# A change to a kernel

A Trainium2 kernel in raw Bass. Each change is traced through the code before it is run; then its result is given, and at the end why.

## The inputs

From the reference program:

~~~python
D_MODEL = 1024
BATCH = 1
SEQ = 512
DEPTH = 2
HEAD_DIM = 64
RET_HEADS = 8
DIL_HEADS = 8
SB_HEADS = D_MODEL // HEAD_DIM
RET_WIDTH = RET_HEADS * HEAD_DIM
DIL_WIDTH = DIL_HEADS * HEAD_DIM
SB_WIDTH = SB_HEADS * HEAD_DIM
HYB_IN = 4 * RET_WIDTH + 3 * DIL_WIDTH
D_FF = 2816
BLOCK = 128
RET_CHUNK = 128
RET_ROPE_THETA = 10000.0
ROPE_THETA = 500000.0
ROPE_DIM = HEAD_DIM // 4
DILATED_PATTERNS = ((128, 1), (512, 4), (2048, 16))
NORM_EPS = 1e-6
GN_EPS = 1e-5
N_EVEN = (DEPTH + 1) // 2
N_ODD = DEPTH // 2
MIX_WIDTH = D_MODEL
POOL_WIDTH = D_MODEL // 2
POOL_WINDOWS = (2, 4, 8, 16)
POOL_GROUPS = len(POOL_WINDOWS)
POOL_GC = POOL_WIDTH // POOL_GROUPS
NSA_HEADS = (MIX_WIDTH - POOL_WIDTH) // HEAD_DIM
KV_GROUPS = 2
HEADS_PER_GROUP = NSA_HEADS // KV_GROUPS
N_BRANCH = 3
CMP_LEN = 32
CMP_STRIDE = 16
SEL_LEN = 64
SEL_TOPN = 16
WINDOW = 512
Q_BLOCK = 128
D_FF_2 = 4 * D_MODEL
ROPE_THETA_2 = 10000.0
EPS = 1e-6
NEG = -1e30
FORCED_SCORE = 1e4
def setup_inputs(seed=0):
    out = dict(first_inputs(seed))
    for name, value in second_inputs(seed + 1).items():
        if name != "x":
            out[name + "_2"] = value
    return out
def setup_inputs(seed=0):
    import zlib
    import numpy as np
    out = dict(_drawn_inputs(seed))
    spreads = {}
    factors = {'ffn1_norm': 3.903,
     'ffn2_norm': 5.185,
     'ret_gn': 6.666,
     'final_norm': 2.67,
     'b_mod_2': 2.736,
     'norm1_2': 6.794,
     'q_norm_2': 8.0,
     'k_norm_2': 8.0}
    for name, (base, spread) in spreads.items():
        noise = np.random.default_rng([zlib.crc32(name.encode()), seed]).standard_normal(out[name].shape)
        drawn = base * np.exp(spread * noise) if base else spread * noise
        out[name] = __import__('jax').numpy.asarray(drawn.astype(out[name].dtype))
    for name, factor in factors.items():
        out[name] = (out[name] * factor).astype(out[name].dtype)
    return out
~~~

## The kernel

This version passes the check below. Parts that the changes do not touch are left out, as marked.

~~~python
from contextlib import ExitStack
import numpy as np
import concourse.bass as bass
from concourse import mybir
P = 128
SEQ = 512
D = 1024
KC = D // P
TB = SEQ // P
HD = 64
DEPTH = 2
D_FF = 2816
# ... lines 13 to 17 left out
N_CMP, CMP_LEN, CMP_STRIDE = 31, 32, 16
POOL_WINDOWS = (2, 4, 8, 16)
NEG = -1e30
EPS, GN_EPS = 1e-6, 1e-5
# ... lines 22 to 46 left out
class Cursor:
    def __init__(self):
        self.slab = 0
        self.proj = 0
# ... lines 51 to 61 left out
        self.late_split = None
# ... lines 63 to 65 left out
        self.rope = 0
        self.hn = 0
# ... lines 68 to 76 left out
        self.pool = 0
        self.base = 0
# ... lines 79 to 84 stand in the diff
        for i in range(lo, hi):
            step(i, i)
# ... lines 87 to 92 left out
def hybrid_stack_kernel(nc, A, out, stop=None):
    def slab_cols(w, c0, c1):
        return ("cols", w, c0, c1)
    phases = []
# ... lines 97 to 101 left out
    def wslice(name, l):
        return A[name][l]
    for l in range(L):
        ffn(3 * l, wslice("ffn1_w_in", l), wslice("ffn1_w_out", l))
        phases.append(("norm", 3 * l + 1, None, None))
        if l % 2 == 0:
            w = A["hyb_w_in"][0]
            def turn(*chunks, of):
# ... lines 110 to 139 left out
    for l in range(L):
        w = wslice("w_in_2", l)
        phases.append(("mods", l))
# ... lines 143 to 160 stand in the diff
            phases.append(("proj", "relu2", [("row", wslice("w_ff1_2", l), half * FF2_HALF * P)] * (FF2_HALF // 2)))
            phases.append(("outp", wslice("w_ff2_2", l), half * FF2_HALF, FF2_HALF // 2, ("mod", l, 5), "act"))
    if stop is not None:
        phases = phases[:stop]
    def slabs_of(ph):
        return {"proj": lambda: len(ph[2]), "outp": lambda: ph[3], "projT": lambda: len(ph[2]),
                "projV": lambda: len(ph[2]), "projG": lambda: 1, "nsa": lambda: 3, "dilated": lambda: 2, "stick": lambda: 6 if ph[1] == 0 else 2,
                "retention": lambda: len(ph[2])}.get(ph[0], lambda: 0)()
    N_SLABS = sum(slabs_of(ph) for ph in phases)
    last_slabs = max(i for i, ph in enumerate(phases) if slabs_of(ph))
    with ExitStack() as ctx:
# ... lines 172 to 195 left out
        nbuf = sb("nbuf", [P, 2, SEQ])
# ... lines 197 to 204 left out
        gates = sb("gates", [P, TB, 24])
# ... lines 206 to 208 left out
        scr = sb("scr", [P, 12, SEQ], F32, at=scr_at)
# ... lines 210 to 213 left out
        hn_r = act[:, 4:6].rearrange("p a t -> p (a t)").rearrange("p (w d) -> p w d", d=HD)
# ... lines 215 to 219 left out
        hid = sb("hid", [P, 2, 32])
        k_cmp = sb("k_cmp", [P, 2, 32])
        v_cmp = sb("v_cmp", [P, 2, 4 * HD])
        p_cmp = nbuf[:, :, :].rearrange("p a t -> p (a t)").rearrange("p (i h n) -> p i h n", i=TB, h=8)
        assert place[0] <= 229368, place[0]
        ps = ctx.enter_context(nc.psum_tensor("ps", [P, 8, SEQ], F32))
        mod_rows = nc.dram_tensor("mod_rows", (DEPTH * 6, D), F32, kind="Internal").ap()
        def C(name, lo=0, n=None):
            at, width = CONST_COLS[name]
            return consts[:, at + lo:at + (width if n is None else lo + n)]
        def PR(name, i, n=1):
            at, _ = PARAM_COLS[name]
            return params[:, at + i:at + i + n]
# ... lines 233 to 265 left out
        def part_hi(eng, i, part, parts):
            if part == 0:
                eng.wait_ge(w_loaded[i % 2], i * 16 + (32 - 16 * (i % 2)))
                eng.wait_ge(s["slab_used"], i - 1)
            cols = slice(part * SLAB // parts, (part + 1) * SLAB // parts)
            ins = eng.copy(w_hi[:, i % 2, cols], raw[:, i % 2, cols])
            if part == parts - 1:
                ins.then_inc(s["w_hi_done"], 1)
        def part_lo(eng, i, part, parts):
            if part == 0:
                eng.wait_ge(s["w_hi_done"], i + 1)
            cols = slice(part * SLAB // parts, (part + 1) * SLAB // parts)
            ins = eng.tensor_tensor(w_lo[:, i % 2, cols], raw[:, i % 2, cols], w_hi[:, i % 2, cols].bitcast(F32), ALU.subtract)
            if part == parts - 1:
                ins.then_inc(s["w_lo_done"], 1)
# ... lines 281 to 300 left out
        def keep_warm(pe, bank, n=1):
            for _ in range(n):
                pe.matmul(ps[:, bank], h_hi[:, 7, 0:P], h_hi[:, 7], start=True, stop=True)
# ... lines 304 to 362 left out
        def pe_proj(pe, c, n, kind):
# ... lines 364 to 371 left out
            def step(j, e):
                pe.wait_ge(s["w_lo_done"], j + (s0 + 1))
                if not isinstance(j, int) or q0 + j >= 2:
                    pe.wait_ge(s["evac_act"], j + (q0 - 1))
                    pe.wait_ge(s["evac_dve"], j + (q0 - 1))
                bank = 4 + 2 * ((q0 + e) % 2)
                if kind == "G":
# ... lines 379 to 382 left out
                                           start=(k == 0 and m == 0), stop=(k == KC - 1 and m == 2))
                    mm.then_inc(s["slab_used"], 1)
# ... lines 385 to 390 stand in the diff
                wbuf, hbuf = (w_hi, w_lo), (h_hi, h_lo)
                for t in range(TB):
# ... lines 393 to 402 left out
            lo = 0
            if q0 < 2:
                for j in range(2 - q0):
                    step(j, j)
                lo = 2 - q0
# ... lines 408 to 410 left out
        def dense_T(pe, c, n):
            for _ in range(n):
                pe.wait_ge(s["w_lo_done"], c.slab + 1)
                pe.wait_ge(s["evac_act"], c.proj - 1)
                pe.wait_ge(s["evac_dve"], c.proj - 1)
                bank = 4 + 2 * (c.proj % 2)
                wbuf, hbuf = (w_hi, w_lo), (h_hi, h_lo)
                for piece in range(2):
                    for k in range(KC):
                        at = k * 256 + piece * P
                        for m, (a, b) in enumerate(THREE):
                            mm = pe.matmul(ps[:, bank + piece], wbuf[a][:, c.slab % 2, at:at + P], hbuf[b][:, k],
                                           start=(k == 0 and m == 0), stop=(k == KC - 1 and m == 2))
                            if piece == 1 and k == KC - 1 and m == 2:
                                mm.then_inc(s["slab_used"], 1)
                                c.slab += 1
                                c.proj += 1
                            yield
# ... lines 429 to 460 left out
        def advance(fill, n):
            for _ in range(n):
                next(fill, None)
        def pe_out_half(pe, c, banks=(2, 3)):
            nb = len(banks)
            wbuf, hbuf = (w_hi, w_lo), (h_hi, h_lo)
            for d in range(KC):
# ... lines 468 to 473 left out
                for k in range(4):
                    at = k * SEQ + (d % 4) * P
                    for m, (a, b) in enumerate(THREE):
                        mm = pe.matmul(ps[:, banks[d % nb]], wbuf[a][:, c.slab % 2, at:at + P], hbuf[b][:, 4 + k],
                                       start=(k == 0 and m == 0), stop=(k == 3 and m == 2))
                        if k == 3 and m == 2:
                            mm.then_inc(s["slab_used" if d % 4 == 3 else "oq_mm"], 1)
# ... lines 481 to 486 stand in the diff
        def pe_outp(pe, c, n, after="act"):
# ... lines 488 to 547 left out
        def beside_proj(eng, c, n, last, step_work, split, a_split=None):
# ... lines 549 to 565 left out
        def a_split_hi(eng, c, j, e, ahead=0):
# ... lines 567 to 572 left out
        def a_split_lo(eng, c, j, e, ahead=0):
# ... lines 574 to 604 left out
        def pe_rope(pe, c, xs, rot):
            for i, (x, o) in enumerate(xs):
                n = c.rope + i
                if n >= 2:
                    pe.wait_ge(s["rope_sin"], n - 1)
                pe.matmul(o, C(rot), x, start=True, stop=True).then_inc(s["rope_rot"], 1)
            c.rope += len(xs)
        def dve_rope(eng, c, xs, cos, sin, tmp):
            for i, (x, o) in enumerate(xs):
                n, width = c.rope + i, x.shape[-1]
                deep = tmp.shape[1] == 4
                xc, xs_ = tmp[:, n % 2 if deep else 0, 0:width], tmp[:, 2 + n % 2 if deep else 1, 0:width]
                if n and not deep:
                    eng.wait_ge(s["rope_done"], n)
                eng.tensor_tensor(xc, x, C(cos, 0, width), ALU.mult).then_inc(s["rope_cos"], 1)
                eng.wait_ge(s["rope_rot"], n + 1)
                eng.tensor_tensor(xs_, o, C(sin, 0, width), ALU.mult).then_inc(s["rope_sin"], 1)
                eng.wait_ge(s["rope_cos"], n + 1)
                eng.wait_ge(s["rope_sin"], n + 1)
                eng.tensor_tensor(x, xc, xs_, ALU.add).then_inc(s["rope_done"], 1)
            c.rope += len(xs)
        def hn_width(x):
            return [(b, min(P, x.shape[-1] - b * P)) for b in range((x.shape[-1] + P - 1) // P)]
        def pe_hn_sum(pe, c, sqs, col):
            c.hnsq += len(sqs)
            pe.wait_ge(s["hn_sq"], c.hnsq)
            for j, x in enumerate(sqs):
                for b, m in hn_width(x):
                    at = col + 8 * j + 2 * b
                    mm = pe.matmul(ps[0:m, 3, at:at + 2], x[:, b * P:b * P + m], C("head_cols"), start=True, stop=True)
            mm.then_inc(s["hn_sum"], 1)
        def act_hn_root(eng, c, m, w):
            c.hnb += 1
            eng.wait_ge(s["hn_ms"], c.hnb)
            eng.activation(hn_s[0:m, 1, 0:w], hn_s[0:m, 0, 0:w], ACT.Sqrt).then_inc(s["hn_rms"], 1)
        def dve_hn_factor(eng, c, m, w, col, upto=None, eps=EPS):
            c.hnb += 1
            ms, y, u = (hn_s[0:m, a, 0:w] for a in range(3))
            eng.wait_ge(s["hn_sum"], c.hnb if upto is None else upto)
            link(eng, eng.tensor_scalar(ms, ps[0:m, 3, col:col + w], eps, None, ALU.add), "hn_ms")
            eng.wait_ge(s["hn_rms"], c.hnb)
            link(eng, eng.reciprocal(y, y))
            link(eng, eng.tensor_tensor(u, ms, y, ALU.mult))
            link(eng, eng.tensor_tensor(u, u, y, ALU.mult))
            link(eng, eng.tensor_scalar(u, u, -0.5, 1.5, ALU.mult, ALU.add))
            r = gn_r if eps == GN_EPS else hn_r if m == P else hn_rk
            link(eng, eng.tensor_tensor(r[0:m, 0:w], y.unsqueeze(2).to_broadcast([m, w, HD]),
                                        u.unsqueeze(2).to_broadcast([m, w, HD]), ALU.mult), "hn_chain")
        def pe_hn_bcast(pe, c, x, o, r, j):
            for b, m in hn_width(x):
                at = 8 * j + 2 * b
                mm = pe.transpose(o[:, b * P:b * P + m], r[0:m, at:at + 2].rearrange("p h d -> p (h d)"),
                                  C("ident")[0:m, 0:m])
            mm.then_inc(s["hn_bcast"], 1)
        def dve_hn_scale(eng, c, x, o, gain):
            c.hn += 1
            eng.wait_ge(s["hn_bcast"], c.hn)
            eng.scalar_tensor_tensor(x, x, gain, o, ALU.mult, ALU.mult).then_inc(s["hn_done"], 1)
        def qk_rows(h):
            return slice((h % 2) * HD, (h % 2) * HD + HD)
        def att_unit(spec, i):
            hp, br = spec["pairs"][i // 4]
# ... lines 667 to 680 left out
        def pe_attention(pe, c, spec, pool=None):
            n = 4 * len(spec["pairs"])
            lo, per = spec["fill"]
            fill = pe_out_half(pe, c)
            for i in range(-1, n + 1):
                if i + 1 < n:
                    hp, br, I = att_unit(spec, i + 1)
                    a = c.att + i + 1
                    pe.wait_ge(s["att_max"], 2 * a)
                    for o in range(2):
                        h = 2 * hp + o
                        pe.matmul(ps[:, o, 0:(I + 1) * P], spec["q"](h)[:, I * P:(I + 1) * P],
                                  spec["k"](br, h)[:, 0:(I + 1) * P], start=True, stop=True).then_inc(s["att_s"], 1)
                if i >= 1 and i % 4 == 0:
# ... lines 695 to 697 left out
                    for I in range(TB):
                        mm = pe.transpose(ps[:, r_bank(ag), I * P:(I + 1) * P],
                                          rec_wide(c)[:, I].rearrange("p o d -> p (o d)"), C("ident"))
# ... lines 701 to 711 stand in the diff
                    hp, br, I = att_unit(spec, i - 1)
# ... lines 713 to 721 left out
                if 0 <= i < n:
                    I = att_unit(spec, i)[2]
                    a = c.att + i
                    pe.wait_ge(s["att_exp"], 2 * (a + 1))
                    for o in range(2):
                        for b in range(I + 1):
                            tr = pe.transpose(ps[:, 6 + o, b * P:(b + 1) * P], p_buf(a, o, SEQ)[:, b * P:(b + 1) * P],
                                              C("ident"))
                        tr.then_inc(s["att_t"], 1)
            c.att += n
            c.attg += n // 4
            c.yt += n // 4
# ... lines 734 to 740 stand in the diff
                    a, ag = c.att + i + 1, c.attg + (i + 1) // 4
# ... lines 742 to 748 left out
                if 0 <= i < n:
                    I = att_unit(spec, i)[2]
# ... lines 751 to 759 left out
                if i >= 0 and i % 4 == 3:
                    ag = c.attg + i // 4
                    eng.wait_ge(s["att_r"], ag + 1)
                    eng.copy(nbuf[:, ag % 2], ps[:, r_bank(ag)]).then_inc(s["att_rc"], 1)
# ... lines 764 to 773 left out
        def dve_attention(eng, c, spec, hook, gain):
            n = 4 * len(spec["pairs"])
            n_mm = c.oq // 4 * 3
            for i in range(n + 2):
                hook(i)
                if i < n:
                    I = att_unit(spec, i)[2]
# ... lines 781 to 786 left out
                        eng.tensor_tensor_reduce(p_buf(a, o, W), ps[:, o, 0:W], C(spec["mask"], SEQ - W, W),
                                                 -HD ** -0.5, -4 * NEG, ALU.add, ALU.min, p_top(a)[:, o:o + 1]
                                                 ).then_inc(s["att_max"], 1)
                if i >= 4 and i % 4 == 0:
# ... lines 791 to 798 left out
                    else:
                        gate = spec["gate"](*spec["pairs"][i // 4 - 1]).unsqueeze(3).to_broadcast([P, TB, 2, HD])
# ... lines 801 to 836 left out
        def link(eng, ins, also=None):
            name = "dve_chain" if eng is nc.vector or "Vector" in type(eng).__name__ else "act_chain"
            if also is not None:
                name = also
            links[name] = links.get(name, 0) + 1
            ins.then_inc(s[name], 1)
            eng.wait_ge(s[name], links[name])
        @block.sync
        def _(sp):
# ... lines 846 to 861 left out
            for pi, ph in enumerate(phases):
# ... lines 863 to 880 left out
                elif ph[0] in ("projT", "projV", "retention") or ph[:2] == ("stick", 0):
                    for col in ph[3] if ph[0] == "stick" else ph[2]:
                        def fill(dst, j):
# ... lines 884 to 887 left out
                elif ph[0] in ("nsa", "dilated") or ph[:2] == ("stick", 1):
                    if ph[0] == "nsa":
                        col = ph[2][0]
                        def fill(dst, j):
# ... lines 892 to 896 left out
                    for col in (0, SEQ):
                        def fill(dst, j):
# ... lines 899 to 902 left out
                elif ph[0] == "projG":
                    def fill(dst, j):
# ... lines 905 to 908 left out
                elif ph[0] == "rope" and not decays_asked:
                    decays_asked = True
                    sp.wait_ge(s["x_ready"], KC * sum(q[0] == "outp" for q in phases[:pi]))
                    sp.dma_start(scr[:, 0:8], A["decays"].rearrange("h p t -> p h t")).then_inc(s["dec_loaded"], 16)
                elif ph[0] == "nsa_pre" and ph[2] == 0:
                    l = ph[1]
                    before = phases[:pi]
                    sp.wait_ge(s["x_ready"], KC * sum(q[0] == "outp" for q in before))
# ... lines 917 to 921 left out
                    sp.wait_ge(s["h_lo_done"], KC * sum(q[0] == "norm" for q in before))
                    sp.dma_start(pool_w, A["pool_w_2"][l].rearrange("g c d -> c g d")).then_inc(s["cm_w"], 16)
            sp.wait_ge(s["x_ready"], KC * sum(ph[0] == "outp" for ph in phases))
# ... lines 925 to 931 left out
        dil_spec = {
# ... lines 933 to 935 left out
            "v": lambda br, h, b: ret_v[:, b, h * HD:(h + 1) * HD],
        }
        def nsa_k(br, h):
# ... lines 939 to 945 stand in the diff
            "v": lambda br, h, b: nsa_v[:, b, br * P + (h // 4) * HD:br * P + (h // 4) * HD + HD],
        }
        gates_T = act[0:24, 7]
# ... lines 949 to 953 left out
        def last_turn(c):
# ... lines 955 to 961 stand in the diff
        SB_W = 2 * SEQ + 2 * P
# ... lines 963 to 991 left out
        k_compressed = k_cmp[:, 0, 0:N_CMP]
# ... lines 993 to 995 left out
        def evac_projection(ph, i, bank, mine):
# ... lines 997 to 1002 left out
            two = slice(2 * mine, 2 * mine + 2)
            if ph[2][0] == 1536:
                return nsa_v[:, two], src
# ... lines 1006 to 1017 stand in the diff
                if ph[0] == "projG":
                    if mine == 0:
                        eng.copy(gates_T, ps[0:24, bank]).then_inc(s[name], 1)
# ... lines 1021 to 1023 left out
                elif not c.deferred:
                    dst, src = evac_projection(ph, i, bank, mine)
                    (eng.copy if mine == 0 else eng.tensor_copy)(dst, src).then_inc(s[name], 1)
                elif ph[0] in ("projT", "retention") and mine == 1:
                    eng.wait_ge(s["rstd_done"], c.norm)
                    for piece in range(2):
                        dst, src = evac_projection(ph, i, bank, piece)
                        scale = ph[4] if ph[0] == "projT" and ph[4] is not None and i < 2 else 1.0
                        ins = eng.scalar_tensor_tensor(dst, src, scale, rstd[:, :], ALU.mult, ALU.mult)
# ... lines 1033 to 1045 left out
        def wait_projections(eng, c):
            eng.wait_ge(s["evac_act"], c.proj)
            eng.wait_ge(s["evac_dve"], c.proj)
        @block.tensor
        def _(pe):
            c = Cursor()
            pe.wait_ge(s["in_loaded"], 32)
            for ph in phases:
# ... lines 1054 to 1090 left out
                    def mid(xs=last_turn(c), n=c.proj):
                        pe.wait_ge(s["evac_dve"], n)
                        pe_rope(pe, c, xs, "rot_dil")
# ... lines 1094 to 1148 left out
                elif ph[0] == "stick":
# ... lines 1150 to 1207 left out
                    for v in range(17):
                        if v + ahead < 16:
                            sb_z(v + ahead)
                        if v < 16:
# ... lines 1212 to 1224 left out
                            elif v >= 4:
                                advance(out_half, 4)
                        if v:
                            sb_o(v - 1)
# ... lines 1229 to 1237 stand in the diff
                    for I in range(TB):
                        for h in range(8):
                            straight = h % 2 == h // 4
                            at = I * P + (h // 2) * 32
# ... lines 1242 to 1248 stand in the diff
                            tr = pe.transpose(ps[:, 2 + g, I * P:(I + 1) * P],
                                              p_cmp[:, I, 4 * g:4 * g + 4].rearrange("p h n -> p (h n)"), C("ident"))
                        tr.then_inc(s["cb_t"], 1)
# ... lines 1252 to 1260 left out
                    def pool(g):
                        pe.wait_ge(s["pl_x"], 4 * l + g + 1)
                        if g >= 2:
                            pe.wait_ge(s["oq_lo"], 8 + 4 * l + g - 1)
                        pe.matmul(ps[:, 2 + g % 2], pool_w[:, g], act[:, 8 + g], start=True, stop=True
                                  ).then_inc(s["pl_mm"], 1)
# ... lines 1267 to 1330 stand in the diff
            c = Cursor()
            split_hi(eng, 0, 0)
            eng.wait_ge(s["in_loaded"], 32)
            eng.activation(c_act[:, :], PR("c", 0, KC), ACT.Silu).then_inc(s["mod_silu"], 1)
            c.pending_split = lambda: split_hi(eng, 1, 1)
            for pi, ph in enumerate(phases):
                last = pi == last_slabs
                if ph[0] == "norm":
                    n = c.norm
                    c.deferred = ph[2] is None
                    for i, k in enumerate(c.order):
                        if c.outs:
                            eng.wait_ge(s["x_ready"], KC * (c.outs - 1) + i + 1)
                        if c.deferred:
                            eng.mul(h_hi[:, k], xT[:, k], PR("norms", ph[1] * KC + k)).then_inc(s["h_hi_done"], 1)
                        eng.activation(act[:, i], xT[:, k], ACT.Square).then_inc(s["sq_done"], 1)
# ... lines 1347 to 1349 left out
                    parts = c.pending_split and not c.deferred
# ... lines 1351 to 1354 left out
                    eng.copy(rstd[:, :], ps[:, 1]).then_inc(s["sums_copied"], 1)
# ... lines 1356 to 1435 left out
                elif ph[0] == "stick":
# ... lines 1437 to 1470 left out
                    for v in range(16):
# ... lines 1472 to 1490 left out
                        else:
# ... lines 1492 to 1494 left out
                            if v in (2, 3):
                                for g in (2 * v - 4, 2 * v - 3):
                                    eng.copy(h_hi[:, 4 + g], act[:, g]).then_inc(s["oq_hi"], 1)
# ... lines 1498 to 1508 left out
                    c.sb += 16
# ... lines 1510 to 1520 stand in the diff
                    for j in range(2):
                        eng.wait_ge(s["cb_mix"], 4 * l + 3 + j)
# ... lines 1523 to 1532 stand in the diff
                    act_attention(eng, c, nsa_spec, hook)
                elif ph[0] == "nsa_pre":
                    l, step = ph[1:]
                    def squares(chunk):
                        eng.wait_ge(s["evac_act"], c.proj)
                        eng.wait_ge(s["evac_dve"], c.proj)
                        for i in range(2):
                            eng.activation(nbuf[:, i], act[:, chunk + i], ACT.Square).then_inc(s["hn_sq"], 1)
                    if step == 0:
# ... lines 1542 to 1571 stand in the diff
                                     k_cmp[g * HD:(g + 1) * HD, 0, 0:N_CMP]).then_inc(s["kd_copy"], 1)
        @block.gpsimd
        def _(eng):
# ... lines 1575 to 1577 left out
            for g in range(DEPTH * 6):
# ... lines 1579 to 1606 left out
                if part == 5:
# ... lines 1608 to 1612 left out
                    for half in range(2):
# ... lines 1614 to 1616 left out
                        ins = eng.tensor_tensor(gmod[:, l, half], gmod[:, l, half],
# ... lines 1618 to 1622 left out
            for pi, ph in enumerate(phases):
# ... lines 1624 to 1630 stand in the diff
                        eng.wait_ge(s["evac_dve"], n_proj - 1 + g // 2)
# ... lines 1632 to 1650 left out
        def _(eng):
            c = Cursor()
# ... lines 1653 to 1658 stand in the diff
                eng.wait_ge(s["ret_gate"], 1)
                eng.tensor_tensor(act[:, g], act[:, g], act[:, 16 + g], ALU.mult).then_inc(s["ret_y"], 1)
            for pi, ph in enumerate(phases):
                last = pi == last_slabs
                if ph[0] == "norm":
# ... lines 1664 to 1683 left out
                    parts = c.pending_split and not c.deferred
# ... lines 1685 to 1760 left out
                            eng.tensor_tensor(dst, st[:, 0:SEQ], st[:, SEQ:], ALU.mult).then_inc(s["evac_dve"], 1)
# ... lines 1762 to 1767 left out
                            eng.tensor_tensor(dst, st, st, ALU.mult).then_inc(s["evac_dve"], 1)
# ... lines 1769 to 1969 left out
                elif ph[0] == "nsa":
# ... lines 1971 to 1976 left out
                    mask = C("mask_cmp").rearrange("p (i n) -> p i n", i=TB)[:, :, 0:N_CMP].unsqueeze(2)
# ... lines 1978 to 1983 left out
                    link(eng, eng.tensor_reduce(blocks(mx), pc, AX, ALU.max))
                    link(eng, eng.tensor_scalar(mx, mx, -1e20, None, ALU.max))
                    for half in range(2):
# ... lines 1987 to 1994 stand in the diff
                    link(eng, eng.tensor_tensor(blocks(den), blocks(den),
# ... lines 1996 to 2001 stand in the diff
                    eng.wait_ge(s["cb_o"], 2 * (l + 1))
# ... lines 2003 to 2014 stand in the diff
                    def gain(d):
# ... lines 2016 to 2018 left out
                    eng.wait_ge(s["x_final"], KC)
# ... lines 2020 to 2026 stand in the diff
                            src = act[:, 16 + 3 * kv].rearrange("p (n j) -> p j n", j=CMP_STRIDE)
                            for a in range(2):
                                pe_ = PR("pe", (2 * l + kv) * CMP_LEN + a * CMP_STRIDE, CMP_STRIDE)
                                ins = eng.tensor_tensor(windows(kv)[:, a * CMP_STRIDE:(a + 1) * CMP_STRIDE],
                                                        src[:, :, a:a + N_CMP],
                                                        pe_.unsqueeze(2).to_broadcast([P, CMP_STRIDE, N_CMP]), ALU.add)
# ... lines 2033 to 2065 stand in the diff
                    if phases[pi + 1][0] != "dilated":
                        c.late_split()
# ... lines 2068 to 2167 left out
~~~

## The check

Each version is built for the chip and then run in the instruction-level simulator with its race detector on. The run must end, and the outputs must be finite and agree with the reference within bounds. A version can fail by a data race, a semaphore race, a deadlock, NaN or inf, wrong values, a read of memory that it has not written, or a refusal by the build. The simulator fills memory that was never written with NaN and refuses most reads of bytes that still belong to an earlier tile.

## Change 1, to the kernel above

~~~diff
--- before.py
+++ after.py
@@ -79,6 +79,7 @@
         self.mid = None
         self.oq = 0
         self.begun = 0
+        self.gates = 0
 def first_then_pairs(eng, lo, hi, step):
     pairs = (hi - lo) // 2
     if pairs < 2:
@@ -143,18 +144,16 @@
         phases.append(("norm", 7 + 2 * l, (l, 0), 6 if l == 0 else None))
         phases.append(("projT", w, [1024, 1280], 16, None))
         phases.append(("nsa_pre", l, 0))
+        phases.append(("projT", w, [512], 12, None))
+        phases.append(("nsa_pre", l, 1))
+        phases.append(("projT", w, [768], 14, None))
+        phases.append(("nsa_pre", l, 2))
         phases.append(("projG", w, [1792], l))
-        phases.append(("nsa_pre", l, 1))
-        phases.append(("projT", w, [512], 12, None))
-        phases.append(("nsa_pre", l, 2))
-        phases.append(("projT", w, [768], 14, None))
         phases.append(("nsa_pre", l, 3))
-        phases.append(("projV", w, [1536], 0))
+        phases.append(("projT", w, [0], 8, None))
         phases.append(("nsa_pre", l, 4))
-        phases.append(("projT", w, [0], 8, None))
-        phases.append(("nsa_pre", l, 5))
-        phases.append(("nsa_pre", l, 6))
-        phases.append(("nsa", l, [256], ("projT", w, [256], 10, None), wslice("w_out_2", l), ("mod", l, 2)))
+        phases.append(("projT", w, [256], 10, None))
+        phases.append(("nsa", l, [1536], ("projV", w, [1536], 0), wslice("w_out_2", l), ("mod", l, 2)))
         phases.append(("outp", wslice("w_out_2", l), 4, 2, ("mod", l, 2), "att"))
         phases.append(("norm", 8 + 2 * l, (l, 3), None))
         for half in range(2):
@@ -385,6 +384,9 @@
                     return
                 if kind == "T":
                     proj_piece_T(pe, s0 + e, bank, 0, False)
+                    if c.mid:
+                        c.mid()
+                        c.mid = None
                     proj_piece_T(pe, s0 + e, bank + 1, 1, True)
                     return
                 width = 256
@@ -481,6 +483,7 @@
                             c.slab += d % 4 == 3
                             c.oq += 1
                         yield
+        POOL_UNITS = (0, 1, 3, 4)
         def half_unit(spec, d):
             lo, per = spec["fill"]
             return lo + (12 * d + 11) // per
@@ -701,11 +704,8 @@
                     mm.then_inc(s["att_r"], 1)
                 if i == 0:
                     wait_projections(pe, c)
-                if pool and i < lo:
-                    if i < 4:
-                        keep_warm(pe, 2, 2)
-                    else:
-                        pool(i - 4)
+                if pool and i in POOL_UNITS:
+                    pool(POOL_UNITS.index(i))
                 if lo <= i < n:
                     advance(fill, per)
                 if i >= 1:
@@ -734,7 +734,8 @@
         def act_attention(eng, c, spec, hook):
             n = 4 * len(spec["pairs"])
             parts = spec["parts"]
-            eng.preload_act_table_set("exp_and_others")
+            if spec["gate"] is None:
+                eng.preload_act_table_set("exp_and_others")
             for i in range(-1, n + 1):
                 if i + 1 < n:
                     I = att_unit(spec, i + 1)[2]
@@ -939,7 +940,7 @@
             straight = h % 2 == h // 4
             return act[qk_rows(h), (17 + br) if straight else (16 + 3 * br)]
         nsa_spec = {
-            "pairs": [(hp, br) for hp in range(4) for br in range(2)], "y": 4, "mask": "mask_causal", "fill": (8, 4), "parts": 4,
+            "pairs": [(hp, br) for hp in range(4) for br in range(2)], "y": 4, "mask": "mask_causal", "fill": (7, 4), "parts": 4,
             "q": lambda h: act[qk_rows(h), 12 + h // 2],
             "gate": lambda hp, br: gates[:, :, :].rearrange("p i (h b) -> p i h b", b=3)[:, :, 2 * hp:2 * hp + 2, br + 1],
             "k": nsa_k,
@@ -955,7 +956,7 @@
             bank = 4 + 2 * ((c.proj - 1) % 2)
             return [(act[:, 20 + a], ps[:, bank + a]) for a in range(2)]
         def cmp_values(g):
-            return ps[0:N_CMP, 2, 128:128 + HD] if g == 0 else ps[0:N_CMP, 3, 64:64 + HD]
+            return ps[0:N_CMP, 2, 128:128 + HD] if g == 0 else ps[0:N_CMP, 0, 64:64 + HD]
         rope_tmp = scr[:, 8:12]
         sb_scr = scr[:, :, :].rearrange("p a t -> p (a t)")
         sb_at = {0: 0, 1: SEQ, 3: SEQ + 3 * P, 2: 2 * SEQ}
@@ -1006,12 +1007,14 @@
             v = ret_v if ph[2][0] in (1024, 3072, 3328) else head_v
             i += ph[3]
             return v[:, two, 256 * i:256 * i + 256], src
-        STEPS = ("rope", "group_norm", "turn", "nsa_pre")
+        STEPS = ("rope", "group_norm", "turn", "nsa_pre", "nsa")
         def beside_projection(eng, c, ph, last, split, mine, name, next_ph=None, only=None):
             for i in range(len(ph[2])) if only is None else [only]:
                 eng.wait_ge(s["slab_used"], c.slab + 1)
                 bank = 4 + 2 * (c.proj % 2)
-                if mine == 0 or i < len(ph[2]) - 1 or next_ph not in STEPS:
+                if split is None:
+                    pass
+                elif mine == 0 or i < len(ph[2]) - 1 or next_ph not in STEPS:
                     split(eng, c.slab + 2, c.slab)
                 else:
                     c.late_split = lambda n=c.slab: split(eng, n + 2, n)
@@ -1229,9 +1232,6 @@
                     c.sb += 16
                 elif ph[0] == "nsa":
                     l = ph[1]
-                    fill = dense_T(pe, c, 1)
-                    advance(fill, 24)
-                    wait_projections(pe, c)
                     pe.wait_ge(s["kd_copy"], 6 * (l + 1))
                     pe.wait_ge(s["rope_done"], c.rope)
                     pe.wait_ge(s["v_bd"], 8 * (l + 1))
@@ -1242,7 +1242,7 @@
                             mm = pe.matmul(ps[:, h % 2, at:at + N_CMP], act[qk_rows(h), 12 + h // 2, I * P:(I + 1) * P],
                                            k_cmp[qk_rows(h), 0 if straight else 1, 0:N_CMP], start=True, stop=True)
                     mm.then_inc(s["cb_s"], 1)
-                    advance(fill, 24)
+                    pe_proj(pe, c, 1, "V")
                     pe.wait_ge(s["cb_w"], l + 1)
                     for g in range(2):
                         for I in range(TB):
@@ -1267,64 +1267,71 @@
                     pe_attention(pe, c, nsa_spec, pool)
                 elif ph[0] == "nsa_pre":
                     l, step = ph[1:]
+                    h0, d0 = 2 + 4 * l, 4 + 7 * l
+                    def k_turn():
+                        pe.wait_ge(s["hn_done"], d0 + 7)
+                        pe_rope(pe, c, [(k_compressed, ps[:, 2, 0:N_CMP])], "rot")
+                    def q_late():
+                        pe.wait_ge(s["hn_chain"], h0 + 3)
+                        pe.wait_ge(s["v_bd"], 8 * (l + 1))
+                        for i in range(2):
+                            pe_hn_bcast(pe, c, act[:, 14 + i], ps[:, i], hn_r, i)
+                        pe_hn_sum(pe, c, [k_cmp[:, 1, 0:N_CMP]], 16)
                     if step == 1:
                         pe.wait_ge(s["x_final"], KC)
                         pe_hn_sum(pe, c, [nbuf[:, 0], nbuf[:, 1]], 0)
                         pe.wait_ge(s["cm_w"], 80 * (l + 1))
                         pe.wait_ge(s["cm_kp"], 2 * (l + 1))
                         w1 = scr[:, 4:12].rearrange("p a t -> p (a t)").rearrange("p (b l o) -> p b l o", b=2, l=CMP_LEN)
-                        gate_proj = c.proj
                         fill = dense_T(pe, c, 1)
                         c.begun = 1
                         for kv in range(2):
                             for j in range(CMP_LEN):
                                 if j % 8 == 0:
                                     advance(fill, 6)
-                                if kv == 0 and j == 16:
-                                    pe.wait_ge(s["evac_act"], gate_proj)
-                                    for b in range(TB):
-                                        tr = pe.transpose(ps[:, 1, b * 24:(b + 1) * 24], gates_T[:, b * P:(b + 1) * P],
-                                                          C("ident")[0:24, 0:24])
-                                    tr.then_inc(s["gate_t"], 1)
+                                if (kv, j) == (0, 16):
+                                    pe.wait_ge(s["hn_chain"], h0 + 1)
+                                    for i in range(2):
+                                        pe_hn_bcast(pe, c, act[:, 17 + i], ps[:, i], hn_r, i)
+                                    pe_hn_sum(pe, c, [nbuf[:, 0], nbuf[:, 1]], 0)
+                                elif (kv, j) == (0, 24):
+                                    pe.wait_ge(s["hn_done"], d0 + 2)
+                                    pe_rope(pe, c, [(act[:, 17 + i], ps[:, i]) for i in range(2)], "rot")
+                                elif (kv, j) == (1, 8):
+                                    pe.wait_ge(s["rope_sin"], c.rope)
+                                    pe.wait_ge(s["hn_chain"], h0 + 2)
+                                    for i in range(2):
+                                        pe_hn_bcast(pe, c, act[:, 12 + i], ps[:, i], hn_r, i)
+                                elif (kv, j) == (1, 24):
+                                    pe.wait_ge(s["hn_done"], d0 + 4)
+                                    pe_rope(pe, c, [(act[:, 12 + i], ps[:, i]) for i in range(2)], "rot")
                                 for g in range(2):
                                     r = slice(g * HD, g * HD + HD)
                                     mm = pe.matmul(ps[r, 2, 32 * kv:32 * kv + N_CMP], w1[r, kv, j], windows(kv)[r, j],
                                                    start=(j == 0), stop=(j == CMP_LEN - 1))
                             mm.then_inc(s["cm_h"], 1)
-                    elif step == 2:
-                        pe.wait_ge(s["hn_chain"], 2 + 4 * l + 1)
-                        pe.wait_ge(s["gate_sig"], l + 1)
-                        for i in range(2):
-                            pe_hn_bcast(pe, c, act[:, 17 + i], ps[:, i], hn_r, i)
+                    elif step == 3:
                         pe.wait_ge(s["cm_act"], 2 * (l + 1))
+                        pe.wait_ge(s["rope_sin"], c.rope)
                         for g in range(2):
                             r = slice(g * HD, g * HD + HD)
                             pe.matmul(ps[r, 2, 64:64 + N_CMP], w2[r, 0], hid[r, 0, 0:N_CMP], start=True, stop=True)
                             mm = pe.matmul(cmp_values(g), hid[r, 1, 0:N_CMP], w2[r, 1], start=True, stop=True)
                         mm.then_inc(s["cm_o"], 1)
-                    elif step == 3:
-                        pe.wait_ge(s["v_bd"], 8 * (l + 1))
                         pe_hn_sum(pe, c, [nbuf[:, 0], nbuf[:, 1]], 0)
-                        pe_hn_sum(pe, c, [k_cmp[:, 1, 0:N_CMP]], 16)
-                        pe.wait_ge(s["hn_done"], 4 + 7 * l + 2)
-                        pe_rope(pe, c, [(act[:, 17 + i], ps[:, i]) for i in range(2)], "rot")
+                        c.gates = c.proj
+                        c.mid = q_late
                     elif step == 4:
-                        pe.wait_ge(s["rope_sin"], c.rope)
-                        pe.wait_ge(s["hn_chain"], 2 + 4 * l + 3)
-                        for i in range(2):
-                            pe_hn_bcast(pe, c, act[:, 12 + i], ps[:, i], hn_r, i)
+                        pe.wait_ge(s["hn_done"], d0 + 6)
+                        pe_rope(pe, c, [(act[:, 14 + i], ps[:, i]) for i in range(2)], "rot")
+                        pe.wait_ge(s["hn_chain"], h0 + 4)
                         pe_hn_bcast(pe, c, k_compressed, ps[:, 2, 192:192 + N_CMP], hn_rk, 0)
-                        pe_hn_sum(pe, c, [nbuf[:, 0], nbuf[:, 1]], 0)
-                    elif step == 5:
-                        pe.wait_ge(s["hn_done"], 4 + 7 * l + 5)
-                        pe_rope(pe, c, [(act[:, 12 + i], ps[:, i]) for i in range(2)], "rot")
-                        pe.wait_ge(s["hn_chain"], 2 + 4 * l + 4)
-                        for i in range(2):
-                            pe_hn_bcast(pe, c, act[:, 14 + i], ps[:, 2 + i], hn_r, i)
-                    elif step == 6:
-                        pe.wait_ge(s["hn_done"], 4 + 7 * l + 7)
-                        pe_rope(pe, c, [(act[:, 14 + i], ps[:, i]) for i in range(2)]
-                                + [(k_compressed, ps[:, 2, 0:N_CMP])], "rot")
+                        pe.wait_ge(s["evac_act"], c.gates)
+                        for b in range(TB):
+                            tr = pe.transpose(ps[:, 3, 128 + b * 24:128 + (b + 1) * 24], gates_T[:, b * P:(b + 1) * P],
+                                              C("ident")[0:24, 0:24])
+                        tr.then_inc(s["gate_t"], 1)
+                        c.mid = k_turn
         @block.scalar
         def _(eng):
             act_e = nc.scalar
@@ -1510,11 +1517,12 @@
                 elif ph[0] == "nsa":
                     l = ph[1]
                     wait_projections(eng, c)
+                    eng.preload_act_table_set("exp_and_others")
                     for half in range(2):
                         eng.wait_ge(s["cb_sub"], 2 * l + half + 1)
                         p = p_cmp[:, 2 * half:2 * half + 2, :, 0:N_CMP]
                         eng.activation(p, p, ACT.Exp, scale=HD ** -0.5).then_inc(s["cb_exp"], 1)
-                    beside_projection(eng, c, ph[3], last, split_hi, 0, "evac_act")
+                    beside_projection(eng, c, ph[3], last, None, 0, "evac_act")
                     for g in range(2):
                         eng.wait_ge(s["cb_t"], 2 * l + g + 1)
                         eng.copy(scr[:, 4 + g], ps[:, 2 + g]).then_inc(s["cb_pt"], 1)
@@ -1523,10 +1531,12 @@
                         eng.copy(act[:, 6 + j], ps[:, 6 + j]).then_inc(s["cb_y"], 1)
                     c.base = 4
                     def hook(i):
-                        if 4 <= i < 8:
-                            g = i - 4
+                        if i in POOL_UNITS:
+                            g = POOL_UNITS.index(i)
                             eng.wait_ge(s["pl_mm"], 4 * l + g + 1)
                             eng.mul(h_hi[:, 4 + g], ps[:, 2 + g % 2], PR("pool_scale", 4 * l + g)).then_inc(s["oq_hi"], 1)
+                        elif 8 <= i < 12:
+                            part_hi(eng, c.slab + 1, i - 8, 4)
                         elif i == 20:
                             eng.wait_ge(s["att_y"], c.yt + 4)
                             a_split_hi(eng, c, 0, 0)
@@ -1542,30 +1552,29 @@
                         squares(17)
                     elif step == 1:
                         act_hn_root(eng, c, P, 16)
-                        eng.wait_ge(s["cm_h"], 2 * (l + 1))
-                        for kv in range(2):
-                            eng.activation(hid[:, kv, 0:N_CMP], ps[:, 2, 32 * kv:32 * kv + N_CMP], ACT.Silu
-                                           ).then_inc(s["cm_act"], 1)
-                        eng.wait_ge(s["gate_t"], l + 1)
-                        eng.activation(gates[:, :, :], ps[:, 1, 0:TB * 24].rearrange("p (b n) -> p b n", b=TB), ACT.Sigmoid).then_inc(s["gate_sig"], 1)
-                    elif step == 2:
                         squares(12)
-                        eng.wait_ge(s["cm_o"], l + 1)
-                        eng.wait_ge(s["v_bd"], 8 * (l + 1))
-                        eng.copy(k_compressed, ps[:, 2, 64:64 + N_CMP]).then_inc(s["cm_k"], 1)
-                        eng.activation(k_cmp[:, 1, 0:N_CMP], ps[:, 2, 64:64 + N_CMP], ACT.Square).then_inc(s["hn_sq"], 1)
-                    elif step == 3:
                         act_hn_root(eng, c, P, 16)
-                        act_hn_root(eng, c, N_CMP, 2)
-                        squares(14)
-                    elif step == 4:
                         eng.wait_ge(s["rope_done"], 16 + 7 * l + 2)
                         for i, ch in enumerate((17, 18)):
                             for g in range(2):
                                 eng.copy(act[(1 - g) * HD:(2 - g) * HD, 16 + 3 * i], act[g * HD:(g + 1) * HD, ch]
                                          ).then_inc(s["kd_copy"], 1)
+                    elif step == 2:
+                        eng.wait_ge(s["cm_h"], 2 * (l + 1))
+                        for kv in range(2):
+                            eng.activation(hid[:, kv, 0:N_CMP], ps[:, 2, 32 * kv:32 * kv + N_CMP], ACT.Silu
+                                           ).then_inc(s["cm_act"], 1)
+                        squares(14)
+                    elif step == 3:
                         act_hn_root(eng, c, P, 16)
-                    elif step == 6:
+                        eng.wait_ge(s["cm_o"], l + 1)
+                        eng.wait_ge(s["v_bd"], 8 * (l + 1))
+                        eng.copy(k_compressed, ps[:, 2, 64:64 + N_CMP]).then_inc(s["cm_k"], 1)
+                        eng.activation(k_cmp[:, 1, 0:N_CMP], ps[:, 2, 64:64 + N_CMP], ACT.Square).then_inc(s["hn_sq"], 1)
+                        act_hn_root(eng, c, N_CMP, 2)
+                    elif step == 4:
+                        eng.wait_ge(s["gate_t"], l + 1)
+                        eng.activation(gates[:, :, :], ps[:, 3, 128:128 + TB * 24].rearrange("p (b n) -> p b n", b=TB), ACT.Sigmoid).then_inc(s["gate_sig"], 1)
                         eng.wait_ge(s["rope_done"], 16 + 7 * (l + 1))
                         for g in range(2):
                             eng.copy(k_cmp[(1 - g) * HD:(2 - g) * HD, 1, 0:N_CMP],
@@ -1624,7 +1633,7 @@
                 if ph[0] != "nsa":
                     continue
                 l = ph[1]
-                n_proj = sum(1 if q[0] == "nsa" else slabs_of(q) for q in phases[:pi] if q[0] in ("proj", "projT", "projV", "projG", "nsa", "retention")) + 1
+                n_proj = sum(1 if q[0] == "nsa" else slabs_of(q) for q in phases[:pi] if q[0] in ("proj", "projT", "projV", "projG", "nsa", "retention"))
                 for g, win in enumerate(POOL_WINDOWS):
                     if g % 2 == 0:
                         eng.wait_ge(s["evac_act"], n_proj - 1 + g // 2)
@@ -1653,6 +1662,10 @@
             split_lo(eng, 0, 0)
             eng.wait_ge(s["in_loaded"], 32)
             c.pending_split = lambda: split_lo(eng, 1, 1)
+            def late():
+                if c.late_split:
+                    c.late_split()
+                c.late_split = None
             def scale(g, bank):
                 dve_hn_scale(eng, c, act[:, g], ps[:, bank], PR("ret_gn", g))
                 eng.wait_ge(s["hn_done"], c.hn)
@@ -1987,8 +2000,8 @@
                         h2 = slice(2 * half, 2 * half + 2)
                         eng.tensor_tensor(pc[:, h2], pc[:, h2], blocks(mx)[:, h2].unsqueeze(3).to_broadcast([P, 2, 8, N_CMP]),
                                           ALU.subtract).then_inc(s["cb_sub"], 1)
-                    beside_projection(eng, c, ph[3], last, split_lo, 1, "evac_dve")
                     eng.wait_ge(s["cb_exp"], 2 * (l + 1))
+                    eng.wait_ge(s["gate_sig"], l + 1)
                     link(eng, eng.tensor_reduce(blocks(den), pc, AX, ALU.add))
                     link(eng, eng.tensor_scalar(den, den, 1e-30, None, ALU.max))
                     link(eng, eng.reciprocal(den, den))
@@ -1996,6 +2009,8 @@
                                                 gates[:, :, :].rearrange("p i (h b) -> p i h b", b=3)[:, :, :, 0], ALU.mult))
                     eng.tensor_tensor(pc, pc, den.rearrange("p (i h) -> p i h", i=TB).unsqueeze(3).to_broadcast([P, TB, 8, N_CMP]),
                                       ALU.mult).then_inc(s["cb_w"], 1)
+                    late()
+                    beside_projection(eng, c, ph[3], last, None, 1, "evac_dve")
                     for j in range(2):
                         eng.wait_ge(s["cb_mix"], 4 * l + 1 + j)
                         eng.tensor_copy(act[:, 4 + j], ps[:, 4 + j]).then_inc(s["cb_o"], 1)
@@ -2003,12 +2018,14 @@
                     eng.wait_ge(s["cb_y"], 2 * (l + 1))
                     c.base = 4
                     def hook(i):
-                        if 6 <= i < 10:
-                            g = i - 6
+                        if i - 3 in POOL_UNITS:
+                            g = POOL_UNITS.index(i - 3)
                             eng.wait_ge(s["oq_hi"], 8 + 4 * l + g + 1)
                             eng.scalar_tensor_tensor(h_lo[:, 4 + g], ps[:, 2 + g % 2], PR("pool_scale", 4 * l + g),
                                                      h_hi[:, 4 + g].bitcast(F32), ALU.mult, ALU.subtract
                                                      ).then_inc(s["oq_lo"], 1)
+                        elif 12 <= i < 16:
+                            part_lo(eng, c.slab + 1, i - 12, 4)
                         elif i == 22:
                             eng.wait_ge(s["att_y"], c.yt + 4)
                             a_split_lo(eng, c, 0, 0)
@@ -2020,7 +2037,7 @@
                     dve_attention(eng, c, nsa_spec, hook, gain)
                 elif ph[0] == "nsa_pre":
                     l, step = ph[1:]
-                    tmp = scr[:, 4:8]
+                    tmp = act[:, 0:4]
                     if step == 0:
                         wait_projections(eng, c)
                         for kv in range(2):
@@ -2033,33 +2050,34 @@
                             ins.then_inc(s["cm_kp"], 1)
                     elif step == 1:
                         dve_hn_factor(eng, c, P, 16, 0)
-                        link(eng, eng.memset(v_cmp[:, :, :], 0.0))
-                    elif step == 2:
+                        late()
                         for i in range(2):
                             dve_hn_scale(eng, c, act[:, 17 + i], ps[:, i], PR("k_norm", 3 * l + 1 + i))
+                        dve_hn_factor(eng, c, P, 16, 0)
+                        eng.wait_ge(s["hn_done"], c.hn)
+                        dve_rope(eng, c, [(act[:, 17 + i], ps[:, i]) for i in range(2)], "cos", "sin", tmp)
+                        for i in range(2):
+                            dve_hn_scale(eng, c, act[:, 12 + i], ps[:, i], PR("q_norm", l))
+                        link(eng, eng.memset(v_cmp[:, :, :], 0.0))
+                        eng.wait_ge(s["hn_done"], c.hn)
+                        dve_rope(eng, c, [(act[:, 12 + i], ps[:, i]) for i in range(2)], "cos", "sin", tmp)
+                    elif step == 3:
                         eng.wait_ge(s["cm_o"], l + 1)
                         for g in range(2):
                             for h in range(4):
                                 eng.tensor_copy(v_cmp[32 * h:32 * h + N_CMP, g, h * HD:(h + 1) * HD], cmp_values(g)
                                                 ).then_inc(s["v_bd"], 1)
-                    elif step == 3:
-                        dve_hn_factor(eng, c, P, 16, 0, upto=2 + 4 * l + 3)
+                        dve_hn_factor(eng, c, P, 16, 0)
+                        late()
+                        for i in range(2):
+                            dve_hn_scale(eng, c, act[:, 14 + i], ps[:, i], PR("q_norm", l))
                         dve_hn_factor(eng, c, N_CMP, 2, 16)
-                        eng.wait_ge(s["hn_done"], c.hn)
-                        dve_rope(eng, c, [(act[:, 17 + i], ps[:, i]) for i in range(2)], "cos", "sin", tmp)
                     elif step == 4:
-                        for i in range(2):
-                            dve_hn_scale(eng, c, act[:, 12 + i], ps[:, i], PR("q_norm", l))
-                        dve_hn_scale(eng, c, k_compressed, ps[:, 2, 192:192 + N_CMP], PR("k_norm", 3 * l))
-                        dve_hn_factor(eng, c, P, 16, 0)
-                    elif step == 5:
-                        eng.wait_ge(s["hn_done"], c.hn)
-                        dve_rope(eng, c, [(act[:, 12 + i], ps[:, i]) for i in range(2)], "cos", "sin", tmp)
-                        for i in range(2):
-                            dve_hn_scale(eng, c, act[:, 14 + i], ps[:, 2 + i], PR("q_norm", l))
-                    elif step == 6:
                         eng.wait_ge(s["hn_done"], c.hn)
                         dve_rope(eng, c, [(act[:, 14 + i], ps[:, i]) for i in range(2)], "cos", "sin", tmp)
+                        dve_hn_scale(eng, c, k_compressed, ps[:, 2, 192:192 + N_CMP], PR("k_norm", 3 * l))
+                        late()
+                        eng.wait_ge(s["hn_done"], c.hn)
                         dve_rope(eng, c, [(k_compressed, ps[:, 2, 0:N_CMP])], "cos_cmp", "sin_cmp", tmp)
                         link(eng, eng.memset(p_cmp[:, :, :, N_CMP:], 0.0))
                 if c.late_split and ph[0] in STEPS and phases[pi + 1][0] not in STEPS:
~~~

### Trace

1. Hunks in order.
- Cursor gains `gates`.
- The phase list becomes projT[1024,1280], pre0, projT[512], pre1, projT[768], pre2, projG, pre3, projT[0], pre4, projT[256], nsa holding V[1536].
- `pe_proj` calls `c.mid` between the pieces of a T slab.
- `POOL_UNITS` (0,1,3,4) replaces units 4 to 7, and the fill starts at unit 7.
- The exp table preload moves for the gated spec.
- `cmp_values(1)` moves from bank 3 to bank 0.
- STEPS gains "nsa", and `split` may be None.
- PE nsa runs V after `cb_s`.
- The nsa_pre bodies on PE, ACT and DVE are reordered, with gate transposes in bank 3 from column 128.
- GpSimd's `n_proj` loses its +1.
- DVE gains `late()`, moves V evacuation after `cb_w`, and uses `act[:, 0:4]` as `tmp`.

2. Slab numbers for one l, taken locally: 1024=0, 1280=1, 512=2, 768=3, G=4, [0]=5, [256]=6, V=7, out=8,9. Is each low split issued before PE needs it? Evacuating slab n defers the split of n+2.
- Slab 3 is deferred at 1 and released at the end of pre0.
- Slab 4 is released by `late()` in pre1, and slab 5 at the end of pre2.
- Slab 6 is released in pre3, slab 7 in pre4, and slab 8 by `late()` in nsa.
- V passes None, so slab 9 comes from `part_hi(eng, c.slab + 1, ...)` with c.slab=8.
`part_hi` waits `slab_used` i-1=8, which is V's own use. `part_lo` waits `w_hi_done` 10. PE needs slab 9 after 48 matmuls at 4 per unit, which is unit 19; DVE's parts sit in hooks 12 to 15. The chain closes.

3. Head-norm counts, h0=2+4l and d0=4+7l. DVE factor order is 17/18, 12/13, 14/15, k_cmp. PE sums follow the same order: step 1 start, (0,16), step 3, `q_late`. ACT squares: 17 in step 0, 12 in step 1, 14 in step 2, k in step 3. `squares(12)` overwrites nbuf after `act_hn_root`, which waits `hn_ms`, which follows `hn_sum`. The `hn_done` targets +2, +4, +6, +7 match scales of 2, 2, 2, 1. Nothing is off by one.

4. Can PE step 1 stall for ever? `dense_T` for 768 waits evacuations at `c.proj - 1`, so only slab 1 must be out. At (0,16) PE needs `hn_chain` h0+1, whose ACT root runs at once. DVE's `late()` needs `w_hi_done` 5, which ACT gives during slab 2. At (0,24) `hn_done` d0+2 follows the broadcasts at (0,16). At (1,8) `rope_sin` follows the rope at (0,24), and h0+2 follows ACT's second root. At (1,24) d0+4 follows. ACT's wait for `rope_done` 16+7l+2 is met inside step 1. No cycle appears.

5. Is `hn_r` rewritten under a PE read? Factor 2 follows both scales of 17/18, each waiting `hn_bcast`. Factor 3 follows the scales of 12/13 likewise. The broadcasts of 14/15 wait `hn_chain` h0+3, and their scales precede the next factor.

6. Banks 0 and 1. The step 3 value matmul into bank 0 waits `rope_sin` c.rope, so DVE has read the rotated q. `q_late` waits `v_bd` 8(l+1) before writing bank 0 again. The step 4 rope waits d0+6. The `cb_s` matmuls wait `rope_done` c.rope. All closed.

7. Banks 2 and 3. ACT reads the k output in bank 2 after `v_bd`, so DVE's value copies are over. The step 4 broadcast into bank 2 follows `q_late`'s wait on `hn_sq`, incremented by ACT's square. `k_turn` waits d0+7, after DVE's read of bank 2. Gate transposes enter bank 3 after `hn_chain` h0+4, past DVE's read. ACT's sigmoid read ends before `gate_sig`; DVE waits that before `cb_w`, and PE waits `cb_w` before transposing into bank 3.

8. Mid hooks: does PE wait on something DVE gives only after that slab? `q_late` runs inside slab 5; DVE pre3 waits the broadcast and the sum before evacuating slab 5, and both are issued mid-slab. `k_turn` runs inside slab 6; DVE pre4 has done the k scale by then, fed by PE step 4. Slab 6's low half was split in pre3. No deadlock.

9. ACT step 1 duplicates k into `act` 16 and 19, the compression sources. DVE read them in step 0, before the ropes ACT waits for. `kd_copy` is 4+2=6 per l, as waited.

10. Pool. pool(2) at unit 3 needs `oq_lo` 8+4l+1, from DVE hook 3; pool(3) at unit 4 needs one more, from hook 4. DVE hooks 3, 4, 6, 7 wait ACT hooks 0, 1, 3, 4. At unit 7 PE first waits `att_max` through unit 7, which DVE issues after hook 7, so the fill finds the splits done and banks 2 and 3 drained. GpSimd's n_proj: [256] is now counted as its own phase and V no longer is, so dropping the +1 lowers the value by one, and the waits still end at [0] and [256].

11. V evacuation. Formerly DVE evacuated before `cb_w`, so PE's wait on `cb_w` also ordered that read ahead of the mixes into banks 4 to 7. Now DVE runs `cb_w`, `late()`, then the evacuation, while ACT's `cb_pt` orders only ACT's share. Does PE wait `evac_dve` before the mixes? Lines 1252 to 1260 are left out. `wait_projections` in `pe_attention` comes too late for the mixes. The order is neither shown nor refuted.

12. `tmp = act[:, 0:4]`. Step 1 needs this move, since `w1` fills `scr[:, 4:12]` while ropes run. `hn_r` is act 4:6, `gates_T` is act 7, pool inputs are 8 to 11, so no printed name overlaps. The places of `windows`, `pool_w` and GpSimd's scratch are left out. Four slots keep `deep` true. Ropes read and write SBUF with one PSUM input, which is legal for VectorE.

13. Table and cursor details. Sigmoid now precedes the explicit exp preload in nsa, and the ungated spec keeps its own. `late()` clears `late_split`, so the tail call cannot repeat it.

14. Weighing. Every printed chain closes. The riskiest new access is DVE's V read, after `cb_w`, of one of the banks 4 to 7 that the mixes write; its closing wait would be in unseen lines, so a data race is the main alternative, with a scratch clash in act 0:4 behind it. The riskiest printed access, `cmp_values(1)` in bank 0, closes with `pe.wait_ge(s["v_bd"], 8 * (l + 1))`. The forecast is a pass, held with modest confidence.

Verdict before the run: it passes the check (chance of passing: 60 in 100).

### Result

The version deadlocked.

~~~text
DeadlockException: Deadlock detected!
simulate(): machine quiescent with 18 timeline(s) still parked — deadlock:
  Core 0: DVE waits for ACT, ACT waits for DVE.
  The program has branches, so an instruction said to be still to come may never run.
  Core 0: DVE is stuck at I-16854 (TensorTensor, kernel.py:277): w_hi_done (Sem107) is 175 and must be >= 176. ACT I-12566 (TensorCopy, kernel.py:270) would add 1, but comes 6 instructions after I-12556, where ACT is stuck; 46 more instructions would add to it.
  Core 0: ACT is stuck at I-12556 (Activation, kernel.py:748): att_max (Sem146) is 56 and must be >= 57. DVE I-18547 (ISA, kernel.py:788) would add 1, but comes 3 instructions after I-16854, where DVE is stuck; 103 more instructions would add to it.
  Core 0: SP is stuck at I-600 (DMACopy, kernel.py:255): w_lo_done (Sem108) is 175 and must be >= 176. DVE I-
~~~

## Trying a fix

DVE at line 277 is `part_lo`, part 0: it waits `w_hi_done` 176, so its slab is 175. ACT's matching `part_hi` copy (line 270) is 6 instructions behind its wait at line 748 for `att_max` 57, which DVE's reduction, 3 instructions behind its own wait, would raise. DVE calls `hook(i)` before unit i's reduction. ACT's loop takes unit i+1 first; its `hook(i)` likely follows, in left-out lines. ACT's last part, at hook 11, therefore needs DVE's unit 12, while the added `elif 12 <= i < 16` makes DVE's unit 12 need that part. SP's cut line waits for `w_lo_done` 176, a consequence. With the parts kept in these hooks, a repair needs two units between ACT's last part and DVE's first. Delaying DVE fits before PE's unit 19. Pool hooks lag three, `a_split` two.

~~~diff
--- before.py
+++ after.py
@@ -2025,6 +2025,6 @@
                                                      h_hi[:, 4 + g].bitcast(F32), ALU.mult, ALU.subtract
                                                      ).then_inc(s["oq_lo"], 1)
-                        elif 12 <= i < 16:
-                            part_lo(eng, c.slab + 1, i - 12, 4)
+                        elif 13 <= i < 17:
+                            part_lo(eng, c.slab + 1, i - 13, 4)
                         elif i == 22:
                             eng.wait_ge(s["att_y"], c.yt + 4)
~~~

DVE now issues unit 12's reduction before it asks for the high half, so ACT can pass its exponential and reach hook 11. The low half ends in hook 16, before PE needs that slab at unit 19 and before any output column of its half. No count changes. Remaining risks are left-out uses of the slab counter and a fault later in the attention or in the second layer that the deadlock hid; they keep the chance short of certain. Chance of passing: 77 in 100.

The patched version passed the check.

The pass bears out the order between the two engines. The try took the place of ACT's hook call from left-out lines, but the deadlock message itself puts ACT's copy at line 270 behind its wait for `att_max` 57. The patch cures the cycle and adds no wait; it was not run on a chip. It gives up one unit of slack before PE's unit 19. Starting ACT's parts at hook 7 would also open the cycle, though no run tested that.

## Why change 1 failed

The rule that decides the case is each engine's program order: a wait can be met only if its increment does not stand behind a wait that this one holds back. Before the change, `beside_projection` with `split_hi` and `split_lo` prepared this slab outside the attention hooks. A chip would hang too (not run): the Trainium skill's page "Debugging Trainium Hangs" names unsatisfiable semaphore waits as a cause.

The trace in hindsight. Step 2 failed. It put "DVE's parts sit in hooks 12 to 15" against PE's need at unit 19, then wrote "The chain closes." That checked the semaphore counts and the deadline, but not what ACT must wait for to reach hook 11.

The printed loops give a strong warning, although the line in which ACT calls its hook is left out. ACT runs `for i in range(-1, n + 1):` and begins with `if i + 1 < n:`, while DVE calls `hook(i)` before it issues unit i's `att_max`. Of the printed nsa hook pairs, only the new one had a distance of one, from ACT's last part to DVE's first.

Step 10 paired the pool hooks correctly, but the same pairing was not made for 11 and 12. "Every printed chain closes" in step 14 is therefore false. Step 11's open question about the V evacuation was not a fault the check found: the patched version keeps that order and passes.

To carry over. When work is spread over loop hooks on two engines, write out what each engine waits for before it reaches its hook. If the producer waits for the consumer's next unit before it calls its own hook, and the consumer calls its hook before it issues that unit, the consumer's hook needs more than one unit of distance.
